# A change to a kernel

A Trainium2 kernel in raw Bass. Each change is traced through the code before it is run; then its result is given, and at the end why.

## The inputs

From the reference program:

~~~python
D_MODEL = 1024
BATCH = 1
SEQ = 512
DEPTH = 2
A_HEADS = 4
A_HEAD_DIM = 128
D_A = A_HEADS * A_HEAD_DIM
CHUNK = 128
B_GROUPS = 4
D_B = D_MODEL - D_A
B_CONV = 3
D_IN_AB = 2 * D_A + 3 * D_B
D_RNN = D_MODEL
LRU_HEADS = 8
LRU_HEAD_DIM = D_RNN // LRU_HEADS
C_CONV = 4
LRU_C = 8.0
N_GROUPS = 4
EXPERTS_PER_GROUP = 8
N_EXPERTS = N_GROUPS * EXPERTS_PER_GROUP
TOP_K = 2
D_EXPERT = 512
MOE_BLOCK = 128
N_EVEN = (DEPTH + 1) // 2
N_ODD = DEPTH // 2
EPS = 1e-6
CHUNK_2 = 64
Q_BLOCK = 128
NEG = -1e30
FOX_HEADS = 4
FOX_DIM = 64
DIFF_HEADS = 4
DIFF_QK = 64
DIFF_V = 2 * DIFF_QK
MLA_HEADS = 4
MLA_NOPE = 64
MLA_ROPE = 32
MLA_V = 64
MLA_Q_RANK = 256
MLA_KV_RANK = 128
ROPE_THETA = 10000.0
D_FF = 2816
CONV_W = 3
MIX_WIDTH = FOX_HEADS * FOX_DIM + DIFF_HEADS * DIFF_V + MLA_HEADS * MLA_V
IN_COLS = sum(IN_SIZES)
_drawn_inputs = setup_inputs
def setup_inputs(seed=0):
    out = dict(first_inputs(seed))
    for name, value in second_inputs(seed + 1).items():
        if name != "x":
            out[name + "_2"] = value
    return out
def setup_inputs(seed=0):
    import zlib
    import numpy as np
    out = dict(_drawn_inputs(seed))
    spreads = {}
    factors = {'c_b_a': 8.0,
     'c_b_x': 7.112,
     'moe_b_rg': 4.892,
     'diff_norm_g_2': 4.125,
     'q_norm_g_2': 8.0,
     'kv_norm_g_2': 8.0,
     'ln2_g_2': 3.183,
     'conv_b_2': 3.207}
    for name, (base, spread) in spreads.items():
        noise = np.random.default_rng([zlib.crc32(name.encode()), seed]).standard_normal(out[name].shape)
        drawn = base * np.exp(spread * noise) if base else spread * noise
        out[name] = __import__('jax').numpy.asarray(drawn.astype(out[name].dtype))
    for name, factor in factors.items():
        out[name] = (out[name] * factor).astype(out[name].dtype)
    return out
~~~

## The kernel

This version passes the check below. Parts that the changes do not touch are left out, as marked.

~~~python
import math
from contextlib import ExitStack
import numpy as np
import concourse.bass as bass
from concourse import mybir
F32 = mybir.dt.float32
F32R = mybir.dt.float32r
BF16 = mybir.dt.bfloat16
I32 = mybir.dt.int32
ALU = mybir.AluOpType
ACT = mybir.ActivationFunctionType
AX = mybir.AxisListType.X
P = 128
T = 512
NT = T // P
D = 1024
KD = D // P
NE = 32
CAP = 64
EPS = 1e-6
NEG = -1e30
UNIT = 2048
NRAW = 4
NSPLIT = 6
NOVER = T // CAP - 1
LAG = 3
BLOCKS = (3, 0, 2, 1)
PACK = [
# ... lines 29 to 32 left out
PCOL = {}
for _name, _n in PACK:
    PCOL[_name] = sum(n for _, n in PACK[:len(PCOL)])
NPACK = sum(n for _, n in PACK)
CONST = [
# ... lines 38 to 40 left out
CCOL = {}
for _name, _n in CONST:
    CCOL[_name] = sum(n for _, n in CONST[:len(CCOL)])
NCONST = sum(n for _, n in CONST)
INS = [
# ... lines 46 to 50 left out
class Engine:
    def __init__(self, nc, eng, name):
        self.e = eng
        self.sem = nc.alloc_semaphore("s_" + name)
        self.n = 0
        self.seen = {}
    def now(self):
        return (self.sem, self.n)
    def did(self, ins):
        ins.then_inc(self.sem, 1)
        self.n += 1
        return (self.sem, self.n)
    def wait(self, *tokens):
        for sem, n in tokens:
            if n > self.seen.get(id(sem), 0):
                self.seen[id(sem)] = n
                self.e.wait_ge(sem, n)
class Banks:
    def __init__(self, nc):
        self.t = [nc.alloc_psum_tensor(f"ps{i}", [P, 512], F32) for i in range(8)]
        self.free = [()] * 8
        self.i = 7
    def take(self, pe):
        self.i = (self.i + 1) % 8
        pe.wait(*self.free[self.i])
        return self.i, self.t[self.i]
class Unit:
    def __init__(self, key, parts, split, pool):
        self.key, self.parts, self.split, self.pool = key, parts, split, pool
        self.raw = self.width = self.arrived = None
        self.halves, self.slots, self.taken = [], [], ()
class Weights:
    def __init__(self, nc, SP, S, V, G):
        self.SP, self.S, self.V, self.G = SP, S, V, G
        self.raw = [nc.alloc_sbuf_tensor(f"raw{i}", [P, UNIT], F32) for i in range(NRAW)]
        self.hi = [nc.alloc_sbuf_tensor(f"whi{i}", [P, UNIT // 2], F32R) for i in range(NSPLIT)]
        self.lo = [nc.alloc_sbuf_tensor(f"wlo{i}", [P, UNIT // 2], F32R) for i in range(NSPLIT)]
        self.sem = [nc.alloc_semaphore(f"s_raw{i}") for i in range(NRAW)]
        self.count = [0] * NRAW
        self.raw_free = [()] * NRAW
        self.split_free = [()] * NSPLIT
        self.plan = []
        self.n_loaded = self.n_taken = self.n_filled = self.n_split = 0
    def add(self, key, parts, split=True, pool=(False, True)):
        self.plan.append(Unit(key, parts, split, pool))
    def fill(self):
        while True:
            while self.n_loaded < len(self.plan) and self.raw_free[self.n_loaded % NRAW] is not None:
                self.load(self.plan[self.n_loaded])
            if self.n_filled == len(self.plan) or self.plan[self.n_filled].raw is None:
                return
            u = self.plan[self.n_filled]
# ... lines 103 to 106 left out
            else:
                self.split(u)
            if not u.split or len(u.halves) == 2:
                self.n_filled += 1
    def load(self, u):
        i, at = self.n_loaded % NRAW, 0
        self.SP.wait(*self.raw_free[i])
        for k, cols, src in u.parts:
            v = self.raw[i][:, at:at + k * cols].rearrange("p (k n) -> p k n", k=k)
            self.SP.e.dma_start(v, src).then_inc(self.sem[i], 16)
            at += k * cols
            self.count[i] += 16
        self.raw_free[i] = None
        u.raw, u.width, u.arrived = i, at, (self.sem[i], self.count[i])
        self.n_loaded += 1
    def split(self, u):
        h, j, w = len(u.halves), self.n_split % NSPLIT, u.width // 2
        self.n_split += 1
        raw, hi, lo = self.raw[u.raw][:, h * w:h * w + w], self.hi[j][:, 0:w], self.lo[j][:, 0:w]
        self.S.wait(u.arrived, *self.split_free[j])
        th = self.S.did(self.S.e.activation(hi, raw, ACT.Copy))
        L = self.G if u.pool[h] else self.V
        L.wait(th, u.arrived, *self.split_free[j])
        tl = L.did(L.e.tensor_tensor(lo, raw, hi.bitcast(F32), ALU.subtract))
        u.halves.append((hi, lo, (th, tl)))
        u.slots.append(j)
        u.taken += (tl,)
        self.split_free[j] = None
        if h == 1:
            self.raw_free[u.raw] = u.taken
    def take(self, key):
        self.fill()
        u = self.plan[self.n_taken]
        assert u.key == key, (u.key, key)
        self.n_taken += 1
        return u
    def done(self, u, h, token):
        if u.split:
            self.split_free[u.slots[h]] = (token,)
        else:
            self.raw_free[u.raw] = (token,)
        self.fill()
def build(nc, A, pack, const, out, cap=CAP):
    with ExitStack() as ctx:
        ctx.enter_context(nc.allow_non_contiguous_dma(reason="small rows"))
        program(nc, A, pack, const, out)
def program(nc, A, pack, const, out):
    PE = Engine(nc, nc.tensor, "pe")
    V = Engine(nc, nc.vector, "dve")
    S = Engine(nc, nc.scalar, "act")
    G = Engine(nc, nc.gpsimd, "pool")
    SP = Engine(nc, nc.sync, "sp")
    banks = Banks(nc)
    W = Weights(nc, SP, S, V, G)
    dve, act, pool, pe = nc.vector, nc.scalar, nc.gpsimd, nc.tensor
    def sb(name, shape, dt=F32):
        return nc.alloc_sbuf_tensor(name, shape, dt)
    X = sb("X", [P, NT, D])
    CT = sb("CT", [P, NCONST])
    PK = sb("PK", [P, NPACK])
    SM = sb("SM", [P, 192])
    XR = sb("XR", [P, 4, 2])
    rbB = sb("rbB", [P, 2, 36])
    fgB = sb("fgB", [P, 2, 4])
    dnB = sb("dnB", [P, 2, 128])
    AT = sb("AT", [P, 16])
    sb_cum = sb("sb_cum", [P, 80])
    LS = sb("LS", [P, 4])
    ONE = sb("ONE", [P, 2])
# ... lines 176 to 178 left out
    def at(off, *dims, dt=F32):
        count[0] += 1
        assert base + 4 * (off + int(np.prod(dims))) <= nc.sbuf_usable_end, (off, dims)
        return nc.alloc_sbuf_tensor_at(f"w{count[0]}_{off}", [P, *dims], dt, offset=base + 4 * off)
    def f32(ap):
        return ap.bitcast(F32)
    HTH = at(0, KD, T, dt=F32R)
    HTL = at(4096, KD, T, dt=F32R)
    def cst(name):
        w = dict(CONST)[name]
        return CT[:, CCOL[name]:CCOL[name] + w]
    def col(name, i):
        return PK[:, PCOL[name] + i:PCOL[name] + i + 1]
    def cols(name, i, n):
        return PK[:, PCOL[name] + i:PCOL[name] + i + n]
    def join(*engines):
        for e in (PE, V, S, G):
            e.wait(*(o.now() for o in (PE, V, S, G)))
    ident = cst("ident")
    junk_free = []
    one_ready = [V.did(dve.memset(ONE[:, 0:1], 1.0))]
    s_in = nc.alloc_semaphore("s_in")
    s_x = [nc.alloc_semaphore(f"s_x{c}") for c in range(NT)]
    s_c = nc.alloc_semaphore("s_c")
    for c in range(NT):
        nc.sync.dma_start(X[:, c, :], A["x"][0, P * c:P * c + P]).then_inc(s_x[c], 16)
    x_written = [(s, 16) for s in s_x]
    nc.scalar.dma_start(CT[:, :], const).then_inc(s_c, 16)
    nc.scalar.dma_start(PK[:, :], pack).then_inc(s_c, 16)
    smalls = [(fgB[:, :, :], A["fgate_b_2"].partition_broadcast(P)), (dnB[:, :, :], A["diff_norm_g_2"].partition_broadcast(P)),
              (rbB[:, :, 0:4], A["moe_b_rg"].partition_broadcast(P)),
              (rbB[:, :, 4:36], A["moe_b_re"].partition_broadcast(P))]
    for dst, src in smalls:
        nc.scalar.dma_start(dst, src).then_inc(s_in, 16)
    for e in (PE, V, G):
        e.wait((s_c, 32), (s_in, 16 * len(smalls)))
    upcoming, loaded = [], {}
    squared = [None] * NT
    def rstd(src, n, width, scratch_out, at):
        for i in range(n):
            t = S.did(act.activation(scratch_out(i), src(i), ACT.Square, accum_out=SM[:, at + i:at + i + 1]))
        return root(at, n, width, t)
    def root(at, n, width, t):
        V.wait(t)
        t = V.did(dve.tensor_scalar(SM[:, at:at + n], SM[:, at:at + n], 1.0 / width, EPS, ALU.mult, ALU.add))
        S.wait(t)
        t = S.did(act.activation(SM[:, at:at + n], SM[:, at:at + n], ACT.Sqrt))
        V.wait(t)
        t = V.did(dve.reciprocal(SM[:, at:at + n], SM[:, at:at + n]))
        V.wait(t)
        return t
    def square(c, src, width, at, ready):
        S.wait(*ready, *junk_free)
        junk_free[:] = [S.did(act.activation(junk[:, 0:width], src, ACT.Square, accum_out=SM[:, at + c:at + c + 1]))]
        return junk_free[0]
    def load_sqrt():
        S.wait(*one_ready)
        one_ready[:] = [S.did(act.activation(ONE[:, 1:2], ONE[:, 0:1], ACT.Sqrt))]
    def square_x(c):
        if squared[c] is None:
            squared[c] = square(c, X[:, c, :], D, 0, [x_written[c]])
    def norm_x(apply):
        ts = []
        for c in range(NT):
            square_x(c)
        for c0, n in ((0, NT - 1), (NT - 1, 1)):
            root(c0, n, D, squared[c0 + n - 1])
            ts += [apply(c) for c in range(c0, c0 + n)]
        squared[:] = [None] * NT
        return ts
    def split_out(hi, lo, bank, gain, t):
        S.wait(t)
        t = S.did(act.activation(hi, bank, ACT.Copy if gain is None else ACT.Identity,
                                 scale=1.0 if gain is None else gain))
        V.wait(t)
        if gain is None:
            return V.did(dve.tensor_tensor(lo, bank, f32(hi), ALU.subtract))
        return V.did(dve.scalar_tensor_tensor(lo, bank, gain, f32(hi), ALU.mult, ALU.subtract))
    def to_features(src, nk, dst, gain, ready, rows=P, lo=None):
        PE.wait(*ready)
        done = []
        for k in range(nk):
# ... lines 261 to 265 left out
            if lo is not None:
                t = split_out(dst(k), lo(k), bank[0:rows, :], g, t)
            elif k % 2:
                V.wait(t)
                if g is None:
                    t = V.did(dve.tensor_copy(dst(k), bank[0:rows, :]))
                else:
                    t = V.did(dve.tensor_scalar(dst(k), bank[0:rows, :], g, None, ALU.mult))
            else:
                S.wait(t)
                t = S.did(act.activation(dst(k), bank[0:rows, :], ACT.Copy if g is None else ACT.Identity,
                                         scale=1.0 if g is None else g))
            banks.free[b] = (t,)
            done.append(t)
        return done
    def hth(k):
        return HTH[:, k, :]
    def htl(k):
        return HTL[:, k, :]
    def norm_features(gain, xn):
        ts = norm_x(lambda c: V.did(dve.tensor_scalar(xn[:, c, :], X[:, c, :], SM[:, c:c + 1], None, ALU.mult)))
        return to_features(lambda c, k: xn[:, c, P * k:P * k + P], KD, hth, gain, ts, lo=htl)
    def plan_cols(key, w, c0, n, order=(0, 1)):
        for j, u in enumerate(order):
            W.add((key, j), [(4, n, w[512 * u:512 * u + 512, c0:c0 + n].rearrange("(k p) n -> p k n", p=P))])
    def dense(key, ks, outs, width, a, evac, ready, feature=False, between=None):
# ... lines 292 to 294 left out
        for si, (ui, nk, h) in enumerate(steps):
            if h == 0:
                unit = W.take((key, ui))
            if between and h == 0:
                between(ui)
            PE.wait(*ready[k0:k0 + nk])
            hi, lo, there = unit.halves[h]
            PE.wait(*there)
            hi, lo = (w.rearrange("p (k n) -> p k n", k=nk) for w in (hi, lo))
            end = si == len(steps) - 1
            ts = []
            for o, (b, bank) in zip(outs, bs):
                for k in range(nk):
                    for pi, (wp, ap) in enumerate(((hi, a[0]), (hi, a[1]), (lo, a[0]))):
                        first = si == 0 and k == 0 and pi == 0
                        last = end and k == nk - 1 and pi == 2
                        if feature:
                            ins = pe.matmul(bank[:, :], wp[:, k, P * o:P * o + P], ap(k0 + k), start=first, stop=last)
                        else:
                            ins = pe.matmul(bank[:, 0:width], ap(k0 + k)[:, P * o:P * o + P], wp[:, k, :],
                                            start=first, stop=last)
                if end:
                    ts.append(PE.did(ins))
            if end:
                for o, (b, bank), t in zip(outs, bs, ts):
# ... lines 320 to 324 left out
    HALF = (4, 4)
    ALL4 = (0, 1, 2, 3)
    H = (hth, htl)
    def scopy(dst, src, t, func=ACT.Copy, **kw):
        S.wait(t)
        return S.did(act.activation(dst, src, func, **kw))
    def plan_out(key, w, order=(0, 1)):
        for n in range(2):
            plan_cols((key, n), w, 512 * n, 512, order)
    def add_to_x(n, last=False):
        def evac(c, bank, t):
            V.wait(t)
            x = X[:, c, 512 * n:512 * n + 512]
            t = x_written[c] = V.did(dve.tensor_tensor(x, bank[:, :], x, ALU.add))
            if last:
                square_x(c)
            return t
        return evac
    def last_product(*tokens):
        S.wait(*tokens)
        for f in upcoming:
            f()
        load_sqrt()
    def project_out(key, a, ready, between=None):
        used = (V.now(), PE.now())
        for n in range(2):
            if n:
                last_product(*used)
            dense((key, n), HALF, ALL4, 512, a, add_to_x(n, n == 1), ready, between=None if n else between)
    def log_sigmoid(dst, src, z, s, q, ready):
        V.wait(*ready)
        t = V.did(dve.tensor_scalar(z, src, -1.0, None, ALU.mult))
# ... lines 357 to 378 left out
        V.wait(t)
        t = V.did(dve.scalar_tensor_tensor(dst, q, -2.0, z, ALU.mult, ALU.add))
        V.wait(t)
        return t
    def plan_ab():
        for s in (2, 3, 4, 1, 0):
            plan_cols(("ab", s), A["ab_w_in"][0], 512 * s, 512)
        plan_out("abo", A["ab_w_out"][0], order=(1, 0))
    def mixer_ab():
        U = at(8192, 4, 512)
        VV = at(10240, 4, 512)
        GB = at(12288, 4, 512)
        GC = at(14336, 4, 512)
        CV = at(16384, 4, 512)
        YA = at(18432, 4, 512)
        WS = at(20480, 4, 128)
        WT = at(20992, 4, 128)
        lnB = at(21504, 512)[:, :]
        XN = at(12288, 4, 1024)
        s_ws = nc.alloc_semaphore("s_ws")
        nc.scalar.dma_start(WS[:, :, :], A["a_ws"][0].rearrange("h t s -> t h s")).then_inc(s_ws, 16)
        nc.scalar.dma_start(lnB, A["a_ln_g"][0].partition_broadcast(P)).then_inc(s_ws, 16)
        hready = norm_features(lambda k: col("norm_mix_g", k), XN)
        G.wait((s_ws, 32))
# ... lines 403 to 408 left out
        def ev2(m, bank, t):
            V.wait(t, tg)
            return V.did(dve.tensor_tensor(GC[:, m, :], bank[:, :], GC[:, m, :], ALU.mult))
        dense(("ab", 4), HALF, ALL4, 512, H, ev2, hready, True)
        V.wait(V.now())
        YCH = at(12288, 4, 512, dt=F32R)
        YCL = at(14336, 4, 512, dt=F32R)
        yconv = []
        for m in range(4):
# ... lines 418 to 426 left out
            V.wait(t)
            yconv.append(split_out(YCH[:, m, :], YCL[:, m, :], y, None, t))
        PE.wait(tw)
        b, bank = banks.take(PE)
        for h in range(4):
            i = pe.transpose(bank[:, P * h:P * h + P], WS[:, h, :], ident)
        t = PE.did(i)
        tw = scopy(WT[:, :, :], bank[:, :].rearrange("p (a b) -> p a b", a=4), t)
        banks.free[b] = (tw,)
        tv = []
        def ev(c, bank, t):
            S.wait(t)
            t = S.did(act.activation(VV[:, c, :], bank[:, :], ACT.Gelu_apprx_tanh, accum_out=SM[:, 8 + c:9 + c]))
            tv.append(t)
            return t
        dense(("ab", 1), HALF, ALL4, 512, H, ev, hready)
        V.wait(tv[-1])
        t = V.did(dve.tensor_scalar(SM[:, 8:12], SM[:, 8:12], 1.0 / 512, None, ALU.mult))
        V.wait(t)
        tc = []
        for c in range(NT):
            tc.append(V.did(dve.tensor_scalar(VV[:, c, :], VV[:, c, :], SM[:, 8 + c:9 + c], None, ALU.subtract)))
        for c in range(NT):
            t = square(c, VV[:, c, :], 512, 12, [tc[c]])
        root(12, NT, 512, t)
        V.wait((s_ws, 32))
        for c in range(NT):
            vdone = V.did(dve.scalar_tensor_tensor(VV[:, c, :], VV[:, c, :], SM[:, 12 + c:13 + c], lnB,
                                                   ALU.mult, ALU.mult))
        uready = []
        def ev_u(c, bank, t):
            uready.append(scopy(U[:, c, :], bank[:, :], t, ACT.Gelu_apprx_tanh))
            return uready[-1]
        dense(("ab", 0), HALF, ALL4, 512, H, ev_u, hready)
        PE.wait(tw, vdone)
        V.wait(*uready)
        for h in range(4):
            b, bank = banks.take(PE)
            t = PE.did(pe.matmul(bank[:, :].rearrange("p (a b) -> p a b", a=4), WT[:, h, :], VV[:, :, P * h:P * h + P],
                                 start=True, stop=True))
            V.wait(t)
            ty = V.did(dve.scalar_tensor_tensor(YA[:, :, P * h:P * h + P], bank[:, :].rearrange("p (a b) -> p a b", a=4),
                                                col("a_ws_b", h), U[:, :, P * h:P * h + P], ALU.add, ALU.mult))
            banks.free[b] = (ty,)
        def transposes(ui):
            if ui == 1:
                yconv.extend(to_features(lambda c, k: YA[:, c, P * k:P * k + P], 4, hth, None, [ty], lo=htl))
        project_out("abo", (lambda k: YCH[:, k, :] if k < 4 else hth(k - 4), lambda k: YCL[:, k, :] if k < 4 else htl(k - 4)),
                    yconv, transposes)
    def plan_lru():
        w = A["c_w_in"][0]
        for key, c0 in ((("xr", 0), 1024), (("xr", 1), 1536), (("gt", 0), 0)):
            plan_cols(key, w, c0, 512)
        W.add("gates", [(8, 128, A["c_w_a"][0].rearrange("h i j -> i h j")),
                        (8, 128, A["c_w_x"][0].rearrange("h i j -> i h j"))], split=False)
        plan_cols(("gt", 1), w, 512, 512)
        plan_out("lruo", A["c_w_out"][0])
    def mixer_rglru():
        XC = at(8192, 8, 512)
        RB = at(12288, 8, 512)
        IB = at(16384, 8, 512)
        XT = at(20480, 4, 512)
        GT = [at(22528, 4, 512), XT]
        AA = at(8192, 8, 512)
        YH = at(8192, 8, 512, dt=F32R)
        YL = at(16384, 8, 512, dt=F32R)
# ... lines 493 to 500 left out
        for s in range(2):
            def ev(o, bank, t, s=s):
# ... lines 503 to 513 left out
                r_xt[m % 4] = (t,)
                xc_ready.append(t)
                return tb
            dense(("xr", s), HALF, ALL4, 512, H, ev, hready, True)
        def gelu_part(s):
            def ev(o, bank, t):
                S.wait(*((q_read[4 + o],) if s else ()))
                return scopy(GT[s][:, o, :], bank[:, :], t, ACT.Gelu_apprx_tanh)
            dense(("gt", s), HALF, ALL4, 512, H, ev, hready, True)
            return S.now()
# ... lines 524 to 530 left out
        for h in range(8):
            for g, dst, bias in ((0, RB, "c_b_a"), (1, IB, "c_b_x")):
                b, bank = banks.take(PE)
                t = PE.did(pe.matmul(bank[:, :], wg_[:, g, h, :], XC[:, h, :], start=True, stop=True))
                banks.free[b] = (scopy(dst[:, h, :], bank[:, :], t, ACT.Sigmoid, bias=col(bias, h)),)
            gated.append(S.now())
        W.done(unit, 0, t)
        ti = []
        for h in range(8):
            G.wait(gated[h], xc_ready[h])
            ti.append(G.did(pool.tensor_tensor(IB[:, h, :], IB[:, h, :], XC[:, h, :], ALU.mult)))
        tb, q_read = [], []
        S.wait(lam_ready)
        for h in range(8):
            S.wait(ti[h], gated[h])
            S.did(act.activation(AA[:, h, :], RB[:, h, :], ACT.Exp, scale=SM[:, 32 + h:33 + h]))
            S.wait(S.now(), *(r_xt[h] if h < 4 else (q_read[h - 4],)))
            t = S.did(act.activation(XT[:, h % 4, :], AA[:, h, :], ACT.Square))
            tb.append(S.did(act.activation(RB[:, h, :], RB[:, h, :], ACT.Tanh, scale=SM[:, 80 + h:81 + h])))
            V.wait(tb[h])
            t = V.did(dve.scalar_tensor_tensor(RB[:, h, :], XT[:, h % 4, :], 1.0, RB[:, h, :], ALU.add, ALU.mult))
            q_read.append(t)
        scanned = []
        ts = []
        for h in range(8):
            S.wait(q_read[h])
            ts.append(S.did(act.activation(RB[:, h, :], RB[:, h, :], ACT.Sqrt)))
        yready = []
        def outputs(s):
            for o in range(4):
                m, y = 4 * s + o, GT[s][:, o, :]
                E, e_ = (G, pool) if s == 0 else (V, dve)
                E.wait(gelus[s], scanned[m])
                t = E.did(e_.tensor_tensor(y, y, RB[:, m, :], ALU.mult))
                V.wait(t)
                yready.append(split_out(YH[:, m, :], YL[:, m, :], y, None, t))
        for h in range(8):
            V.wait(ts[h], ti[h])
            t = V.did(dve.tensor_tensor(IB[:, h, :], IB[:, h, :], RB[:, h, :], ALU.mult))
            V.wait(t)
            scanned.append(V.did(dve.tensor_tensor_scan(RB[:, h, :], AA[:, h, :], IB[:, h, :], 0.0, ALU.mult, ALU.add)))
            if h == 5:
                outputs(0)
        gelus.append(gelu_part(1))
        outputs(1)
        project_out("lruo", (lambda k: YH[:, k, :], lambda k: YL[:, k, :]), yready)
    def plan_moe(layer):
        wg, wu, wd = A["moe_w_gate"][layer], A["moe_w_up"][layer], A["moe_w_down"][layer]
        def rows(w, u):
            return [(4, 512, w[512 * u:512 * u + 512].rearrange("(k p) n -> p k n", p=P))]
# ... lines 581 to 590 left out
    def load_moe(layer):
        gB = at(20480, 1024)
        WR = at(21504, KD, 36)
        s_wr = nc.alloc_semaphore(f"s_wr{layer}")
        nc.scalar.dma_start(gB[:, :], A["norm_ffn_g"][layer].partition_broadcast(P)).then_inc(s_wr, 16)
        nc.scalar.dma_start(WR[:, :, 0:4], A["moe_w_rg"][layer].rearrange("(k p) n -> p k n", p=P)).then_inc(s_wr, 16)
        nc.scalar.dma_start(WR[:, :, 4:36], A["moe_w_re"][layer].rearrange("(k p) n -> p k n", p=P)).then_inc(s_wr, 16)
        loaded["moe", layer] = gB, WR, s_wr
    def moe(layer):
        HB = [at(2048 * j, 4, 1024, dt=BF16) for j in range(3)]
        HF = at(8192, 4, 1024)
        HTF = at(12288, KD, T)
# ... lines 603 to 606 left out
        CB = at(7168, 3, P, dt=BF16)
# ... lines 608 to 621 left out
        L = at(R0, 4, 36)[:, :, :]
        GE = at(R0 + 144, 4, 4)[:, :, :]
        G1 = at(R0 + 160, 4, 4)[:, :, :]
        TM = at(R0 + 176, 4, 32)[:, :, :]
        ES = at(R0 + 304, 4, 8)[:, :, :]
# ... lines 627 to 630 left out
        MASK = at(R0 + 464, 4, 32, dt=BF16)[:, :, :]
        CNT = at(7360, 32)[:, :]
        CMP = at(7392, 32, NOVER)[:, :, :]
        K0 = 6720
        SID = at(K0, 4, 32)[:, :, :]
        GATE = at(K0 + 128, 4, 32)[:, :, :]
        OE = at(K0 + 256, 32)[:, :]
        OS = at(K0 + 288, 32)[:, :]
        ON = at(K0 + 320, 32)[:, :]
        OH = at(K0 + 352, 32)[:, :]
        scs = at(K0 + 384, 16, 4)
        sc = [scs[:, i, :] for i in range(16)]
        BC = scs[:, 12, 0:1]
        GP = [scs[:, 13, 0:2], scs[:, 14, 0:2]]
        GC_ = [scs[:, 13, 2:3], scs[:, 14, 2:3]]
        EI = XR[:, 2 * layer, 0:1].bitcast(I32)
        NI = XR[:, 2 * layer + 1, 0:1].bitcast(I32)
        PE.wait((s_wr, 48), *hready)
        b, bank = banks.take(PE)
# ... lines 650 to 654 left out
        def v(ins):
            t = V.did(ins)
            V.wait(t)
            return t
        def bc(a, shape, axis):
            return a.unsqueeze(axis).to_broadcast(shape)
# ... lines 661 to 665 left out
        gm, gs, gp, vm, m1, m2, ed, p1, p2 = sc[:9]
        def first_max(dst, src, m, pri, n, tmp):
            v(dve.tensor_reduce(m, src, AX, ALU.max))
            v(dve.tensor_tensor(tmp, src, bc(m, [P, 4, n], 2), ALU.is_equal))
            v(dve.tensor_tensor(tmp, tmp, bc(pri, [P, 4, n], 1), ALU.mult))
            v(dve.tensor_reduce(vm, tmp, AX, ALU.max))
            return v(dve.tensor_tensor(dst, tmp, bc(vm, [P, 4, n], 2), ALU.is_equal))
# ... lines 673 to 679 left out
        def by_group(a):
            return a.rearrange("p c (g e) -> p c g e", g=4)
# ... lines 682 to 700 left out
        b, bank = counts = banks.take(PE)
# ... lines 702 to 713 left out
        def blocks():
            t = v(dve.tensor_copy(CNT, counts[1][:, 128:160]))
            v(dve.tensor_tensor(CMP, bc(CNT, [P, 32, NOVER], 2), bc(cst("thr"), [P, 32, NOVER], 1), ALU.is_gt))
            v(dve.tensor_reduce(ON, CMP, AX, ALU.add))
            v(dve.tensor_tensor_scan(OE, cst("ones")[:, 0:32], ON, 0.0, ALU.mult, ALU.add))
            v(dve.tensor_tensor(OS, OE, ON, ALU.subtract))
            v(dve.tensor_copy(NI, OE[:, 31:32]))
            return t, v(dve.memset(BC, 0.0))
        SEL = [at(16384, 4, P, dt=BF16), at(16640, 4, P, dt=BF16)]
        ST = [at(17408, 512, dt=F32R), at(17920, 512, dt=F32R)]
        XG = [at(8192, 2, 8, P, dt=F32R), at(10240, 2, 8, P, dt=F32R)]
        YH = [at(12288, 1024, dt=F32R), at(14336, 1024, dt=F32R)]
        YL = [at(13312, 1024, dt=F32R), at(15360, 1024, dt=F32R)]
        TG = [at(18432, 512), at(18944, 512)]
        TU = [at(19456, 512), at(19968, 512)]
        HS = [at(20480, 4, 64), at(20736, 4, 64)]
        HD = [at(20992, 4, 64), at(21248, 4, 64)]
        HDT = [at(21504, 4, 128, dt=F32R), at(22016, 4, 128, dt=F32R)]
        YT = [at(22528, 512), at(23040, 512)]
        YF = at(23552, 1024)
# ... lines 734 to 741 left out
        def one_hot(p):
            u = p % 2
            V.wait(*r_sel[u])
            return V.did(dve.tensor_tensor(SEL[u][:, :, :].rearrange("p c (e s) -> p c e s", e=2),
                                           cst("iota").unsqueeze(1).unsqueeze(1).to_broadcast([P, 4, 2, CAP]),
                                           SID[:, :, 2 * p:2 * p + 2].unsqueeze(3).to_broadcast([P, 4, 2, CAP]),
                                           ALU.is_equal))
# ... lines 749 to 791 left out
        def expand(kind, e, between):
# ... lines 793 to 808 left out
            return b, bank, t
        def evacuate(dst, b, bank, t, free):
            S.wait(t, *free)
            t = S.did(act.activation(dst[:, :], bank[:, :], ACT.Copy))
            banks.free[b] = (t,)
            return t
# ... lines 815 to 864 left out
        def weigh(p, ready, tgate):
            u = p % 2
            S.wait(tgate, *ready, *r_y[u])
            ta = S.did(act.activation(YH[u][:, :], YF[:, :], ACT.Identity, scale=GC_[u]))
            V.wait(ta)
            t = V.did(dve.scalar_tensor_tensor(YL[u][:, :], YF[:, :], GC_[u], f32(YH[u][:, :]), ALU.mult, ALU.subtract))
            r_yf[0] = (t,)
            r_gp[u] = (t,)
            return t
# ... lines 874 to 893 left out
        src = GATE
# ... lines 895 to 900 left out
        def work(e, point):
            for what, de, j in WORK[e % 4].get(point, ()):
                p = (e + de) // 2
                if what == "pick" and 0 < p < NE // 2:
                    picked[p] = one_hot(p)
                if what == "gather" and 0 < p < NE // 2:
                    xs.setdefault(p, []).extend(gather(p, j, picked[p]))
                if what == "slots" and 1 < p < NE // 2:
                    sl[p] = slots(p, picked[p])
                if what == "combine" and 0 <= p < NE // 2:
                    combine(p // 2, (tw[p], tw[p + 1], sl[p][0], sl[p + 1][0]), j)
        sl[0] = slots(0, picked[0])
        t = picked[1] = one_hot(1)
        sl[1] = slots(1, t)
        for e in range(NE + 2):
# ... lines 916 to 934 left out
            if e == NE + 1:
                load_sqrt()
            if 1 <= e <= NE:
                ys.setdefault((e - 1) // 2, []).extend(contract(e - 1, hid, lambda: work(e, 4)))
# ... lines 939 to 949 left out
        SELO = at(16384, 4, P, dt=BF16)
        SGO = at(16896, 4, P)
        STO = at(17408, 512)
        XGO = at(8192, 8, 64)
        WO = at(10240, 4096)
        YO = at(14336, 1024)
        HG = at(18432, 512)
        HDO = at(18944, 512)
        HDTO = at(20480, 4, 64)
        TM = at(21504, 4, 32)[:, :, :]
        wg, wu, wd = A["moe_w_gate"][layer], A["moe_w_up"][layer], A["moe_w_down"][layer]
        with nc.If(nblocks > 0):
            s_w, s_l = s_loop_w, s_loop
            nc.sync.wait_ge(*PE.now())
            with nc.Fori(0, nblocks):
                n = [0]
                def step(eng, ins):
                    ins.then_inc(s_l, 1)
                    n[0] += 1
                    return n[0]
                def after(eng):
                    eng.wait_ge(s_l, n[0])
                def vs(ins):
                    step(dve, ins)
                    after(dve)
# ... lines 975 to 983 left out
                def fetch(wsrc, kk):
                    after(nc.sync)
                    src = wsrc[bass.ds(e, 1)].rearrange("e (k p) n -> p (e k) n", p=P)
                    nc.sync.dma_start(WO[:, :].rearrange("p (k n) -> p k n", k=kk), src).then_inc(s_w, 16)
                    loads[0] += 16
# ... lines 989 to 992 left out
                vs(dve.tensor_scalar(sc[9][:, 2:3], sc[9][:, 2:3], float(CAP), float(-CAP), ALU.mult, ALU.add))
                for src, dst, off in ((SID, sc[10], sc[9][:, 2:3]), (GATE, sc[11], None)):
                    vs(dve.tensor_tensor(TM, src, bc(OH, [P, 4, 32], 1), ALU.mult))
                    vs(dve.tensor_reduce(dst, TM, AX, ALU.add))
                    if off is not None:
                        vs(dve.tensor_scalar(dst, dst, off, None, ALU.add))
                for c in range(NT):
                    vs(dve.tensor_scalar(SELO[:, c, 0:CAP], cst("iota"), sc[10][:, c:c + 1], None, ALU.is_equal))
                    vs(dve.tensor_scalar(SGO[:, c, 0:CAP], SELO[:, c, 0:CAP], sc[11][:, c:c + 1], None, ALU.mult))
                after(pe)
                for kk in range(KD):
                    for c in range(NT):
                        for q, part in enumerate(HB):
                            i = pe.matmul(banks.t[0][:, CAP * kk:CAP * kk + CAP], part[:, c, P * kk:P * kk + P],
                                          SELO[:, c, 0:CAP], start=(c == 0 and q == 0), stop=(c == NT - 1 and q == 2))
                for c in range(NT):
                    i = pe.transpose(banks.t[1][0:CAP, P * c:P * c + P], SGO[:, c, 0:CAP], ident)
# ... lines 1010 to 1033 left out
                after(pe)
                pe.wait_ge(s_w, loads[0])
                w = WO[:, :].rearrange("p (k n) -> p k n", k=4)
                for m in range(2):
                    for k in range(4):
                        i = pe.matmul(banks.t[5 + m][0:CAP, :], HDTO[:, k, :], w[:, k, 512 * m:512 * m + 512],
                                      start=(k == 0), stop=(k == 3))
                step(pe, i)
                after(dve)
                for m in range(2):
                    vs(dve.tensor_copy(YO[0:CAP, 512 * m:512 * m + 512], banks.t[5 + m][0:CAP, :]))
                for c in range(NT):
                    after(pe)
                    for m in range(2):
                        i = pe.matmul(banks.t[2 * (c % 2) + m][:, :], STO[0:CAP, P * c:P * c + P],
                                      YO[0:CAP, 512 * m:512 * m + 512], start=True, stop=True)
                    step(pe, i)
                    after(dve)
                    for m in range(2):
                        x = X[:, c, 512 * m:512 * m + 512]
                        vs(dve.tensor_tensor(x, banks.t[2 * (c % 2) + m][:, :], x, ALU.add))
                vs(dve.tensor_scalar(BC, BC, 1.0, None, ALU.add))
                nc.all_engine_barrier(sems_to_clear=range(s_loop.num, s_loop.num + 2))
        join()
    s_loop = nc.alloc_semaphore("s_loop")
    s_loop_w = nc.alloc_semaphore("s_loop_w")
    def plan_att(i):
        w = A["w_in_2"][i]
        plan_cols(("mla", i), w, 2308, 416)
        plan_cols(("dq", i), w, 772, 512)
        W.add(("up", i), [(2, 384, A["w_uq_2"][i].rearrange("(k p) n -> p k n", p=P)),
                          (1, 512, A["w_ukv_2"][i].rearrange("(k p) n -> p k n", p=P))], split=False)
        for key, c0, n in (("dk", 1284, 512), ("dv", 1796, 512), ("fv", 512, 260), ("fqk", 0, 512)):
            plan_cols((key, i), w, c0, n)
        plan_out(("atto", i), A["w_o_2"][i])
    def load_att(i):
        LQ = at(24192, 4, 64)
        s_lq = nc.alloc_semaphore(f"s_lq{i}")
        for j, nm in enumerate(("lam_q1_2", "lam_k1_2", "lam_q2_2", "lam_k2_2")):
            nc.scalar.dma_start(LQ[:, j, :], A[nm][i].partition_broadcast(P)).then_inc(s_lq, 16)
        loaded["att", i] = LQ, s_lq
    def attention(i):
        O = at(8192, 4, 1024)
        XN = at(8192, 4, 1024)
        PBT = at(12288, LAG + 1, 512)
        PB = [PBT[:, j, :] for j in range(LAG + 1)]
        PTT = at(14336, 2, 512)
        PTB = [PTT[:, j, :] for j in range(2)]
        BT = at(15360, 2, 512)
        VM = O[:, :, 0:256]
        Q1 = O[:, :, 256:640]
        K1 = O[:, :, 640:1024].rearrange("p c (h n) -> p c h n", h=4)
        CTT = at(12288, 3, 512)
        KR = at(14336, 4, 32)
        QT = at(16384, 4, 512)
        KT = at(18432, 4, 512)
        DQ = at(20480, 4, 512)
        CM = at(22528, 4, 384)
        DK = at(22528, 4, 512)
        DV = at(16384, 4, 512)
        O1B = at(18432, 4, 128)
        SQ = at(18944, 16, 128, dt=BF16)
        FQK = at(20480, 4, 512)
        FV = at(22528, 4, 260)
        NB = at(23568, 512)[:, :]
        CROW = at(24080, 512)
        LQ, s_lq = loaded.pop(("att", i))
        LM = at(24448, 2, 64)
        tr = at(24576, 2, 16)
        hready = norm_features(lambda k: col("ln1_g_2", 8 * i + k), XN)
        def cm_evac(c, bank, t):
            scopy(CM[:, c, :], bank[:, 0:384], t)
            return scopy(KR[:, c, :], bank[:, 384:416], t)
# ... lines 1107 to 1117 left out
        lam_init = 0.8 - 0.6 * math.exp(-0.3 * i)
        nlam = V.did(dve.tensor_scalar(LS[:, 3:4], LS[:, 2:3], -lam_init, None, ALU.add))
        S.wait(S.now())
        rstd(lambda c: CM[:, c, 0:256], NT, 256, lambda c: Q1[:, c, 0:256], 16)
# ... lines 1122 to 1161 left out
        for h in range(4):
            t = V.did(dve.tensor_copy(K1[:, :, h, 64:96], KR[:, :, :]))
        S.wait(nlam)
        dense(("dk", i), HALF, ALL4, 512, H, lambda m, bank, t: scopy(DK[:, m, :], bank[:, :], t), hready, True)
        to_features(lambda c, h: Q1[:, c, 96 * h:96 * h + 96], 4, lambda h: QT[0:96, h, :], None, [t], rows=96)
        to_features(lambda c, h: K1[:, c, h, :], 4, lambda h: KT[0:96, h, :], None, [t], rows=96)
        r_p = [()] * (LAG + 1)
        r_pt = [(), ()]
        r_bt = [(), ()]
        turns = [0]
        def scores(m, job):
            qc, q, k, vals, dv, scale, bias, finish = job
            n = P * (qc + 1)
            mx, sm = AT[:, m % 8:m % 8 + 1], AT[:, 8 + m % 8:9 + m % 8]
            if callable(bias):
                bias = bias()
            b, bank = banks.take(PE)
            t = PE.did(pe.matmul(bank[:, 0:n], q, k[:, 0:n], start=True, stop=True))
            u = m % (LAG + 1)
            V.wait(t, *r_p[u])
            t = V.did(dve.scalar_tensor_tensor(PB[u][:, 0:n], bank[:, 0:n], scale, bias, ALU.mult, ALU.add))
            banks.free[b] = (t,)
            V.wait(t)
            t = V.did(dve.tensor_reduce(mx, PB[u][:, 0:n], AX, ALU.max, negate=True))
            S.wait(t)
            t = S.did(act.activation(PB[u][:, 0:n], PB[u][:, 0:n], ACT.Exp, bias=mx, accum_out=sm))
            return m, job, t
        def turn(m, job, t):
            qc = job[0]
            n = P * (qc + 1)
            u, w_ = m % (LAG + 1), m % 2
            PE.wait(t)
            b, bank = banks.take(PE)
            for j in range(qc + 1):
                ins = pe.transpose(bank[:, P * j:P * j + P], PB[u][:, P * j:P * j + P], ident)
            tp = PE.did(ins)
            r_p[u] = (tp,)
            S.wait(tp, *r_pt[w_])
            tc = S.did(act.activation(PTB[w_][:, 0:n], bank[:, 0:n], ACT.Copy))
            banks.free[b] = (tc,)
            sm = AT[:, 8 + m % 8:9 + m % 8]
            V.wait(t)
            tr_ = V.did(dve.reciprocal(sm, sm))
            return m, job, tc, tr_
        def values(m, job, tc, tr_):
            qc, q, k, vals, dv, scale, bias, finish = job
            w_ = m % 2
            PE.wait(tc)
            b, bank = banks.take(PE)
            for j in range(qc + 1):
                ins = pe.matmul(bank[:, 0:dv], PTB[w_][:, P * j:P * j + P], vals(j), start=(j == 0), stop=(j == qc))
            t = PE.did(ins)
            r_pt[w_] = (t,)
            V.wait(tr_, t)
            banks.free[b] = (finish(bank, AT[:, 8 + m % 8:9 + m % 8]),)
        def to_o(dst):
            def finish(bank, sm):
                return V.did(dve.tensor_scalar(dst, bank[:, 0:64], sm, None, ALU.mult))
            return finish
        def run(jobs, meanwhile=None):
            nj, m0 = len(jobs), turns[0]
            first, second = [], []
            for m in range(nj + LAG + 1):
                if m < nj:
                    first.append(scores(m0 + m, jobs[m]))
                if m == LAG - 1 and meanwhile:
                    meanwhile()
                if LAG <= m < nj + LAG:
                    second.append(turn(*first[m - LAG]))
                if m > LAG:
                    values(*second[m - LAG - 1])
            turns[0] += nj
        mask = cst("mask")
        PE.wait(S.now(), V.now())
        V.wait(PE.now())
        S.wait(PE.now())
        jobs = []
        for h in range(4):
            for qc in BLOCKS:
                jobs.append((qc, QT[0:96, h, P * qc:P * qc + P], KT[0:96, h, :],
                             lambda j, h=h: VM[:, j, 64 * h:64 * h + 64], 64, 96 ** -0.5,
                             mask[:, 512 - P * (qc + 1):512], to_o(O[:, qc, 768 + 64 * h:832 + 64 * h])))
        run(jobs)
        S.wait(PE.now())
        V.wait(PE.now())
        jobs = []
        slopes = [2.0 ** (-2.0 * (h + 1)) for h in range(4)]
        for h in range(4):
            for qc in BLOCKS:
                u = (NT * h + qc) % 4
                def alibi(h=h, fresh=(qc == BLOCKS[0])):
                    w_ = h % 2
                    if fresh:
                        V.wait(V.now())
                        t = V.did(dve.scalar_tensor_tensor(BT[:, w_, :], cst("dist"), -slopes[h], mask, ALU.mult, ALU.add))
                        V.wait(t)
                bias = BT[:, h % 2, 512 - P * (qc + 1):512]
                vals = lambda j, h=h: DV[:, j, P * h:P * h + P]
                o = O[:, qc, 256 + P * h:384 + P * h]
                def f1(bank, sm, u=u):
                    return V.did(dve.tensor_scalar(O1B[:, u, :], bank[:, 0:128], sm, None, ALU.mult))
                def f2(bank, sm, u=u, o=o):
                    V.wait(nlam)
                    t = V.did(dve.tensor_tensor(sm, sm, LS[:, 3:4], ALU.mult))
                    V.wait(t)
                    return V.did(dve.scalar_tensor_tensor(o, bank[:, 0:128], sm, O1B[:, u, :], ALU.mult, ALU.add))
                b1 = (lambda bias=bias, alibi=alibi: (alibi(), bias)[1])
                jobs.append((qc, DQ[0:64, h, P * qc:P * qc + P], DK[0:64, h, :], vals, 128, 0.125, b1, f1))
                jobs.append((qc, DQ[64:128, h, P * qc:P * qc + P], DK[64:128, h, :], vals, 128, 0.125, bias, f2))
        def values_of_diff():
            dense(("dv", i), HALF, ALL4, 512, H, lambda c, bank, t: scopy(DV[:, c, :], bank[:, :], t), hready)
            PE.wait(S.now())
        run(jobs, values_of_diff)
        S.wait(V.now())
        for c in range(NT):
            for h in range(4):
                t = S.did(act.activation(SQ[:, 4 * c + h, :], O[:, c, 256 + P * h:384 + P * h], ACT.Square,
                                         accum_out=SM[:, 64 + 4 * c + h:65 + 4 * c + h]))
        a = SM[:, 64:80]
        V.wait(t)
        t = V.did(dve.tensor_scalar(a, a, 1.0 / 128, EPS, ALU.mult, ALU.add))
        S.wait(t)
        t = S.did(act.activation(a, a, ACT.Sqrt))
        V.wait(t)
        t = V.did(dve.reciprocal(a, a))
        V.wait(t)
        for c in range(NT):
            for h in range(4):
                o = O[:, c, 256 + P * h:384 + P * h]
                t = V.did(dve.scalar_tensor_tensor(o, o, SM[:, 64 + 4 * c + h:65 + 4 * c + h], dnB[:, i, :],
                                                   ALU.mult, ALU.mult))
        V.wait(t)
# ... lines 1294 to 1296 left out
        LF = sb_cum[:, 0:16].rearrange("p (c h) -> p c h", c=4)
        CU = sb_cum[:, 16:32].rearrange("p (c h) -> p c h", c=4)
        V.wait(S.now())
        t = V.did(dve.tensor_tensor(LF, FV[:, :, 256:260], fgB[:, i, :].unsqueeze(1).to_broadcast([P, 4, 4]), ALU.add))
        V.wait(t)
        z = [sb_cum[:, 32 + 16 * j:48 + 16 * j] for j in range(3)]
# ... lines 1303 to 1306 left out
        b, bank = banks.take(PE)
# ... lines 1308 to 1315 left out
        def features_of_o(ks):
            for k, t in zip(ks, to_features(lambda c, j: O[:, c, P * ks[j]:P * ks[j] + P], len(ks),
                                            lambda j: HTH[:, ks[j], :], None, [diff_done, V.now()],
                                            lo=lambda j: HTL[:, ks[j], :])):
                oready[k] = t
        features_of_o((6, 7, 2, 3))
        PE.wait(t)
        b, bank = banks.take(PE)
# ... lines 1324 to 1328 left out
        crow = t
        jobs = []
        PE.wait(S.now(), V.now())
        for h in range(4):
            for qc in BLOCKS:
                def fox_bias(h=h, qc=qc):
# ... lines 1335 to 1345 left out
                    S.wait(*r_bt[u])
                    tb = S.did(act.activation(BT[:, u, 0:n], NB[:, 0:n], ACT.Identity, bias=CU[:, qc, h:h + 1]))
                    G.wait(tb)
                    tb = G.did(pool.affine_select(out=BT[:, u, n - P:n], in_=BT[:, u, n - P:n], compare_op=ALU.is_ge,
# ... lines 1350 to 1353 left out
                r = 64 * (h % 2)
                jobs.append((qc, FQK[r:r + 64, h // 2, P * qc:P * qc + P], FQK[r:r + 64, 2 + h // 2, :],
                             lambda j, h=h: FV[:, j, 64 * h:64 * h + 64], 64, 0.125, fox_bias,
                             to_o(O[:, qc, 64 * h:64 * h + 64])))
        r_bt[0] = r_bt[1] = (V.now(),)
        run(jobs, lambda: features_of_o((4, 5)))
        features_of_o((0, 1))
        project_out(("atto", i), H, oready)
    FFN_PARTS = ((0, (4, 4, 4)), (12, (4, 4, 2)))
    def plan_ffn(i):
        w, wd = A["w_up_2"][i], A["w_down_2"][i]
        for m0, groups in FFN_PARTS:
            m = m0
            for n in groups:
                plan_cols(("fg", i, m), w, P * m, P * n)
                plan_cols(("fu", i, m), w, 2816 + P * m, P * n)
                m += n
            for n in range(2):
                k = m0
                for ui, nk in enumerate(groups):
                    W.add((("fd", i, m0, n), ui),
                          [(nk, 512, wd[P * k:P * (k + nk), 512 * n:512 * n + 512].rearrange("(k p) n -> p k n", p=P))])
                    k += nk
    def ffn(i):
        AH = at(8192, 12, 512, dt=F32R)
        AL = at(14336, 12, 512, dt=F32R)
        GG = at(20480, 4, 512)
        UU = at(22528, 4, 512)
        XN = at(8192, 4, 1024)
# ... lines 1383 to 1385 left out
        def conv(y, bank, f, t, free):
            S.wait(t, *free)
            t = S.did(act.activation(y, bank[:, :], ACT.Identity, bias=col("conv_b_2", 44 * i + f),
                                     scale=col("conv_w_2", 132 * i + 88 + f)))
            for tap in (1, 0):
                d = 2 - tap
                V.wait(t)
                t = V.did(dve.scalar_tensor_tensor(y[:, d:T], bank[:, 0:T - d], col("conv_w_2", 132 * i + 44 * tap + f),
                                                   y[:, d:T], ALU.mult, ALU.add))
            return t
        for m0, groups in FFN_PARTS:
            m = m0
            aready = []
            for n in groups:
                def ev_g(o, bank, t, m=m):
                    t = conv(GG[:, o, :], bank, m + o, t, r_g[o])
                    S.wait(t)
                    r_g[o] = (S.did(act.activation(GG[:, o, :], GG[:, o, :], ACT.Silu)),)
                    return t
                def ev_u(o, bank, t, m=m, m0=m0, r_a=r_a, aready=aready):
                    y = UU[:, o, :]
                    t = tb = conv(y, bank, 22 + m + o, t, r_g[o])
                    V.wait(t, *r_g[o])
                    t = V.did(dve.tensor_tensor(y, y, GG[:, o, :], ALU.mult))
                    S.wait(*r_a)
                    t = split_out(AH[:, m + o - m0, :], AL[:, m + o - m0, :], y, None, t)
                    r_g[o] = (t,)
                    aready.append(t)
                    return tb
                outs = tuple(range(n))
# ... lines 1416 to 1425 left out
    def load_final(g):
        gB = at(22528, 1024)[:, :]
        s_g = nc.alloc_semaphore("s_g" + g)
        nc.scalar.dma_start(gB, A[g].partition_broadcast(P)).then_inc(s_g, 16)
        loaded[g] = gB, s_g
    def final_norm(g, dst):
        gB, s_g = loaded.pop(g)
        V.wait((s_g, 16))
        def apply(c):
            x_written[c] = V.did(dve.scalar_tensor_tensor(dst[:, c, :], X[:, c, :], SM[:, c:c + 1], gB,
                                                          ALU.mult, ALU.mult))
        norm_x(apply)
# ... lines 1438 to 1469 left out
    s_out = nc.alloc_semaphore("s_out")
# ... lines 1471 to 1474 left out
WORK = (
# ... lines 1476 to 1480 left out
POOL_G = ((False, True), (False, True))
POOL_U = ((False, True), (False, True))
POOL_D = ((False, True), (False, True))
STAGES = (("ab", 0), ("moe", 0), ("lru", 0), ("moe", 1), ("fn", 0), ("att", 0), ("ffn", 0), ("att", 1), ("ffn", 1),
          ("out", 0))
def constants():
    c = np.zeros((P, NCONST), np.float32)
    def put(name, a):
        c[:a.shape[0], CCOL[name]:CCOL[name] + dict(CONST)[name]] = a
# ... lines 1490 to 1503 left out
    put("iota", np.tile(np.arange(CAP, dtype=np.float32), (P, 1)))
    put("iota32", np.tile(np.arange(32, dtype=np.float32), (P, 1)))
    put("thr", np.tile(CAP * np.arange(1, NOVER + 1, dtype=np.float32), (P, 1)))
    put("pri4", np.tile(4 - np.arange(4, dtype=np.float32), (P, 1)))
    put("pri8", np.tile(8 - np.arange(8, dtype=np.float32), (P, 1)))
# ... lines 1509 to 1513 left out
def kernel(**inputs):
# ... lines 1515 to 1518 left out
    for name in INS:
        a = np.ascontiguousarray(inputs[name])
        arrays["in_" + name] = a
        aps[name] = nc.dram_tensor("in_" + name, a.shape, F32, kind="ExternalInput").ap()
    pack = np.concatenate([np.ascontiguousarray(inputs[n]).reshape(w, P).T for n, w in PACK], axis=1)
    for name, a in (("pack", np.ascontiguousarray(pack)), ("const", constants())):
        arrays["in_" + name] = a
        aps[name] = nc.dram_tensor("in_" + name, a.shape, F32, kind="ExternalInput").ap()
    out = nc.dram_tensor("out", (1, T, D), F32, kind="ExternalOutput").ap()
# ... lines 1528 to 1531 left out
~~~

## The check

Each version is built for the chip and then run in the instruction-level simulator with its race detector on. The run must end, and the outputs must be finite and agree with the reference within bounds. A version can fail by a data race, a semaphore race, a deadlock, NaN or inf, wrong values, a read of memory that it has not written, or a refusal by the build. The simulator fills memory that was never written with NaN and refuses most reads of bytes that still belong to an earlier tile.

## Change 1, to the kernel above

~~~diff
--- before.py
+++ after.py
@@ -205,15 +205,18 @@
     x_written = [(s, 16) for s in s_x]
     nc.scalar.dma_start(CT[:, :], const).then_inc(s_c, 16)
     nc.scalar.dma_start(PK[:, :], pack).then_inc(s_c, 16)
-    smalls = [(fgB[:, :, :], A["fgate_b_2"].partition_broadcast(P)), (dnB[:, :, :], A["diff_norm_g_2"].partition_broadcast(P)),
-              (rbB[:, :, 0:4], A["moe_b_rg"].partition_broadcast(P)),
-              (rbB[:, :, 4:36], A["moe_b_re"].partition_broadcast(P))]
-    for dst, src in smalls:
-        nc.scalar.dma_start(dst, src).then_inc(s_in, 16)
     for e in (PE, V, G):
-        e.wait((s_c, 32), (s_in, 16 * len(smalls)))
+        e.wait((s_c, 32))
     upcoming, loaded = [], {}
     squared = [None] * NT
+    def load_smalls():
+        smalls = [(fgB[:, :, :], A["fgate_b_2"].partition_broadcast(P)),
+                  (dnB[:, :, :], A["diff_norm_g_2"].partition_broadcast(P)),
+                  (rbB[:, :, 0:4], A["moe_b_rg"].partition_broadcast(P)),
+                  (rbB[:, :, 4:36], A["moe_b_re"].partition_broadcast(P))]
+        for dst, src in smalls:
+            nc.scalar.dma_start(dst, src).then_inc(s_in, 16)
+        V.wait((s_in, 16 * len(smalls)))
     def rstd(src, n, width, scratch_out, at):
         for i in range(n):
             t = S.did(act.activation(scratch_out(i), src(i), ACT.Square, accum_out=SM[:, at + i:at + i + 1]))
@@ -453,6 +456,7 @@
         for c in range(NT):
             vdone = V.did(dve.scalar_tensor_tensor(VV[:, c, :], VV[:, c, :], SM[:, 12 + c:13 + c], lnB,
                                                    ALU.mult, ALU.mult))
+        load_smalls()
         uready = []
         def ev_u(c, bank, t):
             uready.append(scopy(U[:, c, :], bank[:, :], t, ACT.Gelu_apprx_tanh))
@@ -1055,6 +1059,7 @@
                 vs(dve.tensor_scalar(BC, BC, 1.0, None, ALU.add))
                 nc.all_engine_barrier(sems_to_clear=range(s_loop.num, s_loop.num + 2))
         join()
+        load_sqrt()
     s_loop = nc.alloc_semaphore("s_loop")
     s_loop_w = nc.alloc_semaphore("s_loop_w")
     def plan_att(i):
@@ -1213,10 +1218,11 @@
             t = PE.did(ins)
             r_pt[w_] = (t,)
             V.wait(tr_, t)
+            S.wait(tr_, t)
             banks.free[b] = (finish(bank, AT[:, 8 + m % 8:9 + m % 8]),)
         def to_o(dst):
             def finish(bank, sm):
-                return V.did(dve.tensor_scalar(dst, bank[:, 0:64], sm, None, ALU.mult))
+                return S.did(act.activation(dst, bank[:, 0:64], ACT.Identity, scale=sm))
             return finish
         def run(jobs, meanwhile=None):
             nj, m0 = len(jobs), turns[0]
@@ -1259,9 +1265,9 @@
                 vals = lambda j, h=h: DV[:, j, P * h:P * h + P]
                 o = O[:, qc, 256 + P * h:384 + P * h]
                 def f1(bank, sm, u=u):
-                    return V.did(dve.tensor_scalar(O1B[:, u, :], bank[:, 0:128], sm, None, ALU.mult))
+                    return S.did(act.activation(O1B[:, u, :], bank[:, 0:128], ACT.Identity, scale=sm))
                 def f2(bank, sm, u=u, o=o):
-                    V.wait(nlam)
+                    V.wait(S.now())
                     t = V.did(dve.tensor_tensor(sm, sm, LS[:, 3:4], ALU.mult))
                     V.wait(t)
                     return V.did(dve.scalar_tensor_tensor(o, bank[:, 0:128], sm, O1B[:, u, :], ALU.mult, ALU.add))
~~~

### Trace

1. The hunks, in order.
- Setup: the four small loads (`fgB`, `dnB`, `rbB`; semaphore `s_in`) move into `load_smalls`. The startup wait of PE, V and G drops to `(s_c, 32)`. Only V later waits for `s_in` at 64.
- `mixer_ab`: `load_smalls()` is called after the `vdone` loop.
- `moe`: `load_sqrt()` is added after `join()`. It touches `ONE[:, 1:2]` and the ACT semaphore.
- `values`: `S.wait(tr_, t)` is added. `to_o` changes from a DVE `tensor_scalar` to an ACT `activation`, reading a PSUM bank and `AT`, writing `O`.
- Diff jobs: `f1` moves to ACT and writes `O1B`. `f2` replaces `V.wait(nlam)` by `V.wait(S.now())`.

2. Small loads. Four DMAs add 16 each to `s_in`, and `V.wait((s_in, 64))` is met only by the full total, which the Trainium skill (DMA page) gives as the point where all data has landed. Could ACT hold the DMAs behind V while V waits for them? ACT instructions ahead of the DMAs, such as the squares waiting on `tc[c]` and `root`'s Sqrt, need only V instructions emitted before the new V wait. No cycle. The destinations have no earlier printed access. The printed readers of `dnB` and `fgB` are `dve` instructions in `attention`, behind V's wait. The reader of `rbB` is in omitted lines of `moe`, so its engine cannot be stated; `ab` is the first stage and the load precedes it.

3. `load_sqrt()` after `join()`. It waits on `one_ready`, then writes `ONE[:, 1:2]` and replaces the token. Successive writes of that column are each behind the previous ACT token, and `ONE[:, 0:1]` was set by the memset at the start. It stands outside `nc.If`, so the ACT count is unconditional. Closed.

4. Operands of the new ACT finish. The input is a PSUM bank `[:, 0:64]` or `[:, 0:128]`, fp32. The output is SBUF fp32. `scale=sm` is a `[P, 1]` column, a form the Trainium skill (ScalarE page) allows. `sm` is made by the ACT accumulator and then by the DVE reciprocal `tr_`; `S.wait(tr_, t)` covers the reciprocal and the value matmul. The bank is released by `banks.free[b] = (finish(...),)`, now an ACT token that `take` makes PE wait for. Closed.

5. Reuse of `AT` column `8 + m % 8`. The ACT finish of job m runs at trip m+4, and the Exp of job m+8 overwrites the column at trip m+8. With three takes per trip, the bank of values(m), take k, returns at take k+8, which is turn(m+4) in trip m+7. PE waits for the finish token there, ACT then waits for `tp`, and the Exp of m+8 comes later on ACT. The reuse is ordered.

6. `O1B`. Slot `u = (4h + qc) % 4 = qc`. `f1` of job m writes it and `f2` of job m+1 reads it; `V.wait(S.now())` in `f2` includes `f1`, emitted one trip before. For the next head, `f1` of job m+8 overwrites on ACT what DVE read in job m+1. That `f1` waits for `tr_` of job m+8, emitted by V at trip m+11, after `f2` of m+1 at trip m+5. Ordered. `O1B` lies at 18432, over `KT`; `S.wait(PE.now())` between the runs covers the MLA readers of `KT`.

7. Was `V.wait(nlam)` needed? `f2` reads `LS[:, 3:4]`, written by V. `values` already makes V wait for `tr_`, a V count above `nlam`. Closed by that wait. `S.now()` names only ACT instructions already emitted, so no cycle forms.

8. MLA outputs, `O[:, qc, 768+...]`, over `K1`. `PE.wait(S.now(), V.now())` and `S.wait(PE.now())` stand before the run, so the `K1` transposes are finished when ACT writes. The readers, `features_of_o((6, 7, 2, 3))`, come after the whole diff run, in which PE waits for many later ACT tokens (`PE.wait(tc)`). Covered.

9. Fox outputs, `O[:, qc, 64h:64h+64]`, now written by ACT. The reader is `features_of_o((0, 1))` right after the run, with ready list `[diff_done, V.now()]`. Does that list include the finish? Before the change the finish was the last V instruction, so `V.now()` named it. Now `V.wait(tr_, t)` adds no count, and the last V count is `tr_` of job 15.

10. PE's other ACT orderings at the end, with nj = 16 and LAG = 3.
- Trip 17: turn(14), values(13).
- Trip 18: turn(15), values(14).
- Trip 19: values(15) only; `scores` ended at trip 15.

The latest ACT token PE awaits is `tc` of job 15, through `PE.wait(tc)` in values(15). ACT's queue is copy(15), then finish(14), then finish(15). So PE is ordered after finish(13), but not after 14 or 15.

11. Could a bank take close it? Call the take of values(15) K. Going back: values(14) is K-1, turn(15) K-2, values(13) K-3, turn(14) K-4, values(12) K-5, turn(13) K-6, values(11) K-7. The transposes for k=0 take K+1, the bank of K-7, and wait for finish(11). Those for k=1 take K+2, the bank of K-6, and wait for the copy of job 13. Neither reaches finish(14) or finish(15). Four lines of the `to_features` loop and its take are partly left out, but the printed `PE.wait(*ready)` is the place where input tokens enter.

12. The bytes. `BLOCKS = (3, 0, 2, 1)`, so jobs 14 and 15 are head 3 with qc 2 and 1, writing `O[:, 2, 192:256]` and `O[:, 1, 192:256]`. The transposes for k=1 read `O[:, c, 128:256]` for c = 0 to 3, which contain both. ACT must wait for the value matmul of job 15 and then read PSUM, while PE goes straight on to the transposes. An ACT write and a PE read of the same SBUF bytes have nothing between them. `split_out` of k=0 runs on ACT and V after PE's transposes, and PE does not wait for it before k=1.

13. The mid-run `features_of_o((4, 5))` reads diff outputs 512:768, written by V through `f2` and the norm, with `diff_done` and `V.now()`. Still covered.

14. Weighing. The moved loads, the table preload, `O1B`, `AT` and the MLA outputs are closed by named waits. The fox outputs are not: their engine moved from DVE to ACT while the consumer's list still names `V.now()`. The missing order exists on every schedule, in both attention layers, and a race detector should report it before values are compared. The forecast is a data race on `O` between ACT's last fox finishes and PE's transposes.

Verdict before the run: it fails with a data race (chance of passing: 5 in 100).

### Result

The version failed with a data race.

~~~text
RaceCondition: Single-core race (core 0)
WRITE(w150_8192_21335) without proper synchronization with prior op READ(w150_8192_21335) which is PE instruction #10029, but this WRITE is only synchronized with PE instructions through #10020.
Prior Instruction I-24352 :  PE Matmult out=[dt.float32@ps1_set+256:[[512, 128], [1, 128]]] in=[dt.float32@CT_set:[[2355, 128], [1, 128]], dt.float32@w150_8192_21335_set+2176:[[4096, 128], [1, 128]]] start_tensor_calc=True stop_tensor_calc=True is_transpose=True tile_size=(128, 128) tile_position=(0, 0) 
Current Instruction I-24332 : ACT Activation wait:S[s_pe]>=1480 out=[dt.float32@w150_8192_21335_set+2240:[[4096, 128], [1, 64]]] in=[dt.float32@ps6_set:[[512, 128], [1, 64]], 0, dt.float32@AT_set+14:[[16, 128], [1, 1]], 0] func=ActivationFunctionType.Identity  update:S[s_act]++1
~~~

## Trying a fix

Steps 9 to 12 found it: ACT's WRITE at +2240 is `O[:, 2, 192:256]` (AT+14, fox job 14); PE's prior READ at +2176 is the k=1 transpose. A repair must order PE behind ACT's last finish; before `features_of_o((0, 1))` suffices, since other readers are covered.

~~~diff
--- before.py
+++ after.py
@@ -1364,4 +1364,5 @@
         r_bt[0] = r_bt[1] = (V.now(),)
         run(jobs, lambda: features_of_o((4, 5)))
+        PE.wait(S.now())
         features_of_o((0, 1))
         project_out(("atto", i), H, oready)
~~~

After the run, `S.now()` names finish(15), the last ACT instruction, so every fox write to `O` precedes the k=0 and k=1 transposes in both layers. That finish needs only V and PE instructions emitted earlier, so no cycle forms, and no count or space changes. The remaining risk is a later fault that the first report hid, such as one resting on left-out lines; the printed readers of `O`, `O1B` and `AT` look ordered. Chance of passing: 92 in 100.

The patched version passed the check.

The pass confirms that one wait, `PE.wait(S.now())` before `features_of_o((0, 1))`, closes the reported race, and no other was reported; the patched version was not run on a chip. It cures the fault and keeps the whole change. It gives up the overlap of the k=0 transposes with the finishes of jobs 14 and 15, which the old `V.now()` also excluded. Adding `S.now()` to the ready list in `features_of_o` is another place to mend.

## Why change 1 failed

A token list orders a reader only behind the instructions that its tokens cover and what those instructions themselves waited for. Before the change the last fox finish was a V instruction, so `V.now()` protected these columns. The rule comes from the code's token list and the message. The Trainium skill (architecture page) says engines run in parallel and unsynchronised access to one memory is a real hazard. On a chip PE could transpose stale columns (not run).

The trace in hindsight. The forecast was right. Steps 9 to 12 decided it: the stale `V.now()`, the last ACT token PE awaits, the bank takes and the bytes. They hold. Step 2 left the engine reading `rbB` open because those lines are left out; the patched version keeps the moved loads and the added `load_sqrt()`, and its pass settles both for the simulator only. It also keeps the ACT form of `f1` and the `V.wait(S.now())` in `f2`, so steps 5 to 8 now have a pass behind them as well as the code.

To carry over. When a result's last write moves to another engine, check every consumer whose ready list is `V.now()` or a similar engine count. Follow the last jobs of the run, where later copies and bank takes may no longer order the writes.
